# A change to a kernel

A Trainium2 kernel in Tile for eight cores. Each change is traced through the code before it is run; then its result is given, and at the end why.

## The inputs

From the reference program:

~~~python
D_MODEL = 2048
BATCH = 1
SEQ = 512
DEPTH = 2
HEAD_DIM = 128
GRID_W = 64
NA_HEADS = 6
NA_WIN_H = 8
NA_WIN_W = 16
DN_HEADS = 6
DN_CONV = 5
DN_CHUNK = 64
MEM_HEADS = 4
MEM_LEN = 256
DIFF_HEADS = 6
DIFF_VDIM = 2 * HEAD_DIM
Q_BLOCK = 128
ROPE_THETA = 10000.0
EPS = 1e-6
N_EVEN = (DEPTH + 1) // 2
N_ODD = DEPTH // 2
NA_W = NA_HEADS * HEAD_DIM
DN_W = DN_HEADS * HEAD_DIM
MEM_W = MEM_HEADS * HEAD_DIM
DIFF_W = DIFF_HEADS * DIFF_VDIM
MIX_W = NA_W + DN_W + MEM_W
EVEN_IN = 4 * NA_W + 4 * DN_W + 4 * DN_HEADS + 2 * MEM_W
ODD_IN = 4 * DIFF_W + 2 * MEM_W
kernel_name = 'hybrid_grid_encoder_block'
_drawn_inputs = setup_float32
def setup_float32(seed: int = 0) -> dict:
    key = jax.random.key(0)
    keys = iter(jax.random.split(key, 40))
    def nrm(shape, scale):
        return jax.random.normal(next(keys), shape, jnp.float32) * scale
    def gain(shape):
        return 1.0 + nrm(shape, 0.05)
    D = D_MODEL
    return {
        'x': nrm((BATCH, SEQ, D), 1.0),
        'mem': nrm((BATCH, MEM_LEN, D), 1.0),
        'mem_norm_g': gain((D,)),
        'e_ln_g': gain((N_EVEN, D)),
        'e_w_in': nrm((N_EVEN, D, EVEN_IN), D ** -0.5),
        'e_w_mem_kv': nrm((N_EVEN, D, 2 * MEM_W), D ** -0.5),
        'e_w_out': nrm((N_EVEN, MIX_W, D), MIX_W ** -0.5),
        'na_q_norm': gain((N_EVEN, HEAD_DIM)),
        'na_k_norm': gain((N_EVEN, HEAD_DIM)),
        'na_rpb': nrm((N_EVEN, NA_HEADS, 2 * NA_WIN_H - 1, 2 * NA_WIN_W - 1), 0.1),
        'dn_conv_w': nrm((N_EVEN, DN_CONV, 3 * DN_W), DN_CONV ** -0.5),
        'dn_a_log': jnp.log(jax.random.uniform(next(keys), (N_EVEN, 2, DN_HEADS), jnp.float32, 1.0, 16.0)),
        'dn_dt_bias': nrm((N_EVEN, 2, DN_HEADS), 0.1),
        'dn_out_norm': gain((N_EVEN, HEAD_DIM)),
        'e_mem_q_norm': gain((N_EVEN, HEAD_DIM)),
        'e_mem_k_norm': gain((N_EVEN, HEAD_DIM)),
        'o_ln_g': gain((N_ODD, D)),
        'o_w_in': nrm((N_ODD, D, ODD_IN), D ** -0.5),
        'o_w_mem_kv': nrm((N_ODD, D, 2 * MEM_W), D ** -0.5),
        'o_w_out': nrm((N_ODD, MIX_W, D), MIX_W ** -0.5),
        'df_q_norm': gain((N_ODD, HEAD_DIM)),
        'df_k_norm': gain((N_ODD, HEAD_DIM)),
        'df_lambda': nrm((N_ODD, 4, HEAD_DIM), 0.1),
        'df_subln': gain((N_ODD, DIFF_VDIM)),
        'o_mem_q_norm': gain((N_ODD, HEAD_DIM)),
        'o_mem_k_norm': gain((N_ODD, HEAD_DIM)),
    }
def setup_float32(seed=0):
    import zlib
    import numpy as np
    out = dict(_drawn_inputs(seed))
    spreads = {}
    factors = {'mem_norm_g': 8.0,
     'na_q_norm': 8.0,
     'na_k_norm': 8.0,
     'na_rpb': 8.0,
     'dn_dt_bias': 8.0,
     'dn_out_norm': 2.832,
     'e_mem_q_norm': 8.0,
     'e_mem_k_norm': 8.0,
     'df_q_norm': 3.924,
     'df_k_norm': 3.598,
     'df_subln': 12.436,
     'o_mem_q_norm': 8.0,
     'o_mem_k_norm': 8.0}
    for name, (base, spread) in spreads.items():
        noise = np.random.default_rng([zlib.crc32(name.encode()), seed]).standard_normal(out[name].shape)
        drawn = base * np.exp(spread * noise) if base else spread * noise
        out[name] = __import__('jax').numpy.asarray(drawn.astype(out[name].dtype))
    for name, factor in factors.items():
        out[name] = (out[name] * factor).astype(out[name].dtype)
    return out
def setup_inputs():
    return {k: jnp.asarray(v).astype(jnp.bfloat16) for k, v in setup_float32(0).items()}
~~~

## The kernel

This version passes the check below. Parts that the changes do not touch are left out, as marked.

~~~python
import math
import contextlib
import numpy as np
import ml_dtypes
import concourse.bass as bass
from concourse.replica_groups import get_cc_xor_peer_info
from concourse import mybir
BF = mybir.dt.bfloat16
F32 = mybir.dt.float32
HF = mybir.dt.float16
AF = mybir.ActivationFunctionType
OP = mybir.AluOpType
AX = mybir.AxisListType
EPS = 1e-6
NW = (0, 0, 66, 14)
D, T, HD = 2048, 512, 128
NEG = -1e30
SC = HD ** -0.5
LAM_INIT = 0.8 - 0.6 * math.exp(-0.3 * 1)
# ... lines 20 to 135 left out
class _Order:
# ... lines 137 to 141 left out
    def run(self, gens):
        q = [[g, []] for g in gens]
        while q:
            pick, best = None, None
            for e in q:
                if any(isinstance(n, str) and n not in self.ev for n in e[1]):
                    continue
                r = max([self.c.ready(n) for n in e[1] if not isinstance(n, str)] + [0.0])
                if r <= self.c.free["pe"] + 0.1:
                    pick = e
                    break
                if best is None or r < best[0]:
                    best = (r, e)
            if pick is None:
                pick = best[1]
            try:
                y = next(pick[0])
                pick[1] = list(y) if isinstance(y, (list, tuple)) else [y]
            except StopIteration:
                q.remove(pick)
def kernel(tc, ins, outs):
# ... lines 163 to 165 left out
    PE, V, A, G, SP = [_Eng(e, n, clk) for e, n in ((nc.tensor, "pe"), (nc.vector, "v"), (nc.scalar, "a"), (nc.gpsimd, "g"), (nc.sync, "sp"))]
# ... lines 167 to 171 left out
    d_uf = nc.inline_tensor(C["uf"], name="c_uf")
    d_sel = nc.inline_tensor(C["sel"], name="c_sel")
    d_coh = nc.inline_tensor(C["coh"], name="c_coh")
    pid = nc.partition_id()
# ... lines 176 to 178 left out
    w0 = kview(ins["e_w_in"][0])
# ... lines 180 to 184 left out
    with es:
        cp = es.enter_context(tc.sbuf_pool(name="cp", bufs=1))
# ... lines 187 to 190 left out
        def psf(tag="ps", shape=(128, 512), dt=F32):
            t_ = ps.tile(list(shape), dt, name="pst_" + tag, tag=tag, bufs=NB[tag])
            h = hist[tag]
            nm = t_[:].tensor.name
            if len(h) >= NB[tag]:
                h.sort(key=lambda k: clk.last.get(k, 1e9))
                clk.tm[nm] = clk.last.get(h.pop(0), 0.0) + 0.1
            h.append(nm)
            return t_
        def pst16(tag="ps"):
            return psf(tag, (128, 1024), HF)
        xr = cp.tile([128, 4, D], BF, name="xr")
        hx = cp.tile([128, 8, 2 * T + 8], HF, name="hx")
        W2 = cp.tile([128, 16, 4, 256], BF, name="W2")
        mixall = cp.tile([128, 8, 2, T], HF, name="mixall")
        hT2 = hx
        mine2 = cp.tile([128, 2 * T + 8], HF, name="mine2")
        mine = mine2[:, 0:2 * T].rearrange("p (a f) -> p a f", a=2)
        x1b = cp.tile([128, 2, T], HF, name="x1b")
        xown = cp.tile([128, 4, 256], BF, name="xown")
        oall = hx[:].bitcast(BF).rearrange("p r f -> p (r f)")[:, 0:8192].rearrange("p (t r f) -> p t r f", t=4, r=8)
        Wo = [xr[:, 2 * i:2 * i + 2, :].rearrange("p b d -> p (b d)").rearrange("p (k f) -> p k f", k=16) for i in range(2)]
        cbf = cp.tile([128, C["cbf"].shape[1]], BF, name="cbf")
        cmk = cp.tile([128, 512], BF, name="cmk")
        chf = cp.tile([128, C["chf"].shape[1]], HF, name="chf")
        cid = cp.tile([128, 128], BF, name="cid")
        idf = cp.tile([128, 128], F32, name="idf")
        uf = cp.tile([128, 4, 128], F32, name="uf")
        sel = cp.tile([128, 6], F32, name="sel")
        rowsE = cp.tile([16, 128], BF, name="rowsE")
        rowsA = cp.tile([37, 128], BF, name="rowsA")
        rowsB = cp.tile([11, 128], BF, name="rowsB")
        coh = cp.tile([62, 191], BF, name="coh")
        rp = cp.tile([16, 62], BF, name="rp")
        cols = cp.tile([128, 64], F32, name="cols")
# ... lines 226 to 230 left out
        identh = cp.tile([128, 128], HF, name="identh")
        ident = identh[:]
        hh = pid % 6
        xb = x.rearrange("(b p) d -> p b d", p=128)
        abv = cp.tile([128, 2, 12], BF, name="abv")
        V.memset(rp[:], 0.0)
        SP.dma_start(out=cid[:], in_=d_cid[:, :])
        for cb in range(4):
            SP.dma_start(out=xr[:, :, cb * 512:(cb + 1) * 512], in_=xb[:, :, cb * 512:(cb + 1) * 512])
        G.dma_start(out=sel[:], in_=d_sel[bass.ds(pid, 1), :, :].rearrange("c p n -> (c p) n"))
        G.dma_start(out=abv[:, 0, :], in_=ins["dn_a_log"][0].rearrange("a b -> (a b)").partition_broadcast(128))
        G.dma_start(out=abv[:, 1, :], in_=ins["dn_dt_bias"][0].rearrange("a b -> (a b)").partition_broadcast(128))
        A.dma_start(out=rowsE[:], in_=ins["e_ln_g"][0].rearrange("(k p) -> k p", p=128))
# ... lines 244 to 248 left out
        rpb = ins["na_rpb"][0][bass.ds(hh, 1), :, :].rearrange("h r e -> (h r) e")
        for j in (1, 0, 2):
            row(A, rowsA, 16, f"conv{j}", ins["dn_conv_w"][0][:, bass.ds(hh * 128 + j * 768, 128)], 5)
        row(A, rowsA, 16, "mem_g", ins["mem_norm_g"].rearrange("(k p) -> k p", p=128), 16)
        for nm in ["na_q_norm", "na_k_norm", "dn_out_norm", "e_mem_q_norm", "e_mem_k_norm", "o_mem_k_norm"]:
            row(G, rowsA, 16, nm, ins[nm][:, :], 1)
        G.dma_start(out=rp[0:15, 0:31], in_=rpb)
        G.dma_start(out=rp[1:16, 31:62], in_=rpb)
        G.dma_start(out=coh[:], in_=d_coh[:, :])
        for nm in ["df_q_norm", "df_k_norm", "o_mem_q_norm"]:
            row(G, rowsB, 53, nm, ins[nm][:, :], 1)
        row(G, rowsB, 53, "subln", ins["df_subln"][0].rearrange("(k p) -> k p", p=128), 2)
        row(G, rowsB, 53, "lam", ins["df_lambda"][0], 4)
        row(G, rowsB, 53, "o_ln", ins["o_ln_g"][0].rearrange("(c k p) -> c k p", p=128, k=2)[bass.ds(pid, 1), :, :].rearrange("c k p -> (c k) p"), 2)
        ones = cp.tile([128, 128], BF, name="ones")
        V.memset(ones[:], 1.0)
        epsT = cp.tile([128, 1], F32, name="epsT")
        V.memset(epsT[:], EPS)
        lnsc = cp.tile([128, 1], F32, name="lnsc")
# ... lines 268 to 270 left out
        G.tensor_copy(out=idf[:], in_=identb)
        tp = psf("ps", (128, 1024), BF)
        PE.transpose(tp[:, :16], rowsE[:, :], identb[:16, :16])
        V.tensor_copy(cols[:, 0:16], tp[:, :16])
        def col(name, k=0):
            return cols[:, R[name] + k:R[name] + k + 1]
# ... lines 277 to 283 stand in the diff
            if eng is A:
                A.activation(junk[:], src, AF.Square, accum_out=ss[:, hf, tb:tb + 1])
            else:
                V.scalar_tensor_tensor(out=junk[:], in0=src, scalar=1.0, in1=src, op0=OP.mult, op1=OP.mult, accum_out=ss[:, hf, tb:tb + 1])
        def xpose(xt, k, nb, tags=TAGS):
            p = psf(tags[k % len(tags)], (128, 1024), BF)
            for b in range(nb):
                PE.transpose(p[:, b * 128:(b + 1) * 128], xt[:, b, k * 128:(k + 1) * 128], identb)
            return p[:, :nb * 128]
        rcT = cp.tile([128, 4], F32, name="rcT")
# ... lines 294 to 300 stand in the diff
            V.tensor_copy(rcb[:, :nb, :], rc_[:].unsqueeze(2).to_broadcast([128, nb, 128]))
            return rc_, rcb
        def rowbc(rcb, nb, nm):
            pr = psf("iv")
            for tb in range(nb):
                PE.matmul(pr[:, tb * 128:(tb + 1) * 128], lhsT=rcb[:, tb, :], rhs=ident, start=(tb == 0), stop=(tb == nb - 1))
            Rb_ = cp.tile([128, nb * 128], F32, name="Rb" + nm) if nb == 2 else RbT
            A.copy(Rb_[:], pr[:, :nb * 128])
            return Rb_
        def xprep():
# ... lines 311 to 323 stand in the diff
            V.tensor_copy(cols[:, 16:53], tp[:, :37])
            for i, nm in enumerate(["na_q_norm", "e_mem_q_norm"]):
                V.tensor_scalar(out=gs[:, i:i + 1], in0=col(nm), scalar1=SC, scalar2=None, op0=OP.mult)
        def proj(wslice, hs, n=T, tag="pj", ko=range(16)):
            m = 16 * len(hs)
            yield [wslice(0)]
            p = psf(tag)
# ... lines 331 to 335 left out
        def rms_bc(srcs, n, count, bias_exp=None, dt=F32, sc=0.25, tg=("f32", 4)):
            sqs_ = []
            for s in srcs:
                sq = wk.tile([128, T], HF, name="sq", bufs=2) if tg[0] == "f32" else wk.tile([128, T], HF, name="sq", tag="sqd", bufs=1)
                A.activation(sq[:, :n], s, AF.Square, scale=sc)
                sqs_.append(sq)
            yield [sq[:] for sq in sqs_]
            p = psf()
# ... lines 344 to 346 left out
            A.activation(l[:, :n], p[:, :n], AF.Ln, scale=1.0 / (count * sc * sc), bias=epsT[:])
            r = l if dt == F32 else wk.tile([128, T], dt, name="rbcb", bufs=1)
            if bias_exp is None:
                A.activation(r[:, :n], l[:, :n], AF.Exp, scale=-0.5)
            else:
                A.activation(r[:, :n], l[:, :n], AF.Exp, scale=-0.5, bias=bias_exp)
            return r
        def silu_to(dst, src, gain=None, tg=("f32", 4)):
            e = wk.tile([128, T], F32, name="sge", tag=tg[0], bufs=tg[1])
            A.activation(e[:], src, AF.Exp, scale=-1.0)
            A.activation(e[:], e[:], AF.Ln, bias=1.0)
            A.activation(e[:], e[:], AF.Exp, scale=-1.0)
# ... lines 359 to 370 left out
        def softmax(sp, n, dst, mul=None):
            m = wk.tile([128, 1], F32, name="smm", bufs=4)
            V.tensor_reduce(out=m[:], in_=sp, axis=AX.X, op=OP.max, negate=True)
            e = wk.tile([128, T], HF, name="sme", bufs=3)
            s = wk.tile([128, 1], F32, name="sms", bufs=4)
            A.activation(e[:, :n], sp, AF.Exp, bias=m[:], accum_out=s[:])
# ... lines 377 to 387 left out
        gs = cp.tile([128, 3], F32, name="gs")
# ... lines 389 to 397 left out
        def mem_kv(ly, mTs, rm, Rm, Wk, Wv, KT, Vm):
# ... lines 399 to 401 left out
            for mb in range(2):
                p = psf("pj")
                for k in range(16):
                    PE.matmul(p[:, :256], lhsT=mTs[0](k)[:, mb * 128:(mb + 1) * 128], rhs=Wv[:, k, :], start=(k == 0), stop=(k == 15))
                    if k % 4 == 3 and k < 15:
                        yield []
                A.activation(Vm[:, mb, :], p[:, :256], AF.Copy, scale=rm[:, mb:mb + 1])
        def mem_attn(groups, qT, sg, KT, Vm):
# ... lines 410 to 412 left out
            def finish():
                a, qb, gi, Pt = pend.pop(0)
                ga, qbs, dst, cb = groups[gi]
                transpose_probs(Pt, 2, PTs[gi], qb - qbs[0])
                if qb == qbs[-1]:
# ... lines 418 to 420 left out
                    op = psf("iv")
# ... lines 422 to 424 left out
                    if cb:
                        cb()
            for a, qb, gi in steps:
                if gi not in PTs:
                    PTs[gi] = wk.tile([128, 4, T], HF, name="PT")
                sp = psf("sc")
# ... lines 431 to 439 left out
        KT2 = cp.tile([128, 2, 256], HF, name="KT2")
        Vm2 = cp.tile([128, 2, 256], HF, name="Vm2")
        def keep_warm(src, n):
            if n == 0:
                return
            p = psf("sc")
            for _ in range(n):
                PE.matmul(p[:], lhsT=src[:, 0:128], rhs=src, start=True, stop=True)
        with tc.If(pid < 6) as cmp:
            with tc.sbuf_pool(name="a0", bufs=1) as ap:
                Wj = {}
                mixw = mixall[:].bitcast(BF).rearrange("p r a f -> p (r a f)").rearrange("p (i k n) -> p i k n", i=4, k=16)
                def ldw(nm, j):
                    if len(Wj) in (1, 2, 3, 4):
                        Wj[nm] = mixw[:, len(Wj) - 1]
# ... lines 455 to 466 stand in the diff
                for j in range(4):
                    SP.dma_start(out=W2[:, :, j, :], in_=w2[:, :, bass.ds(pid * 256 + j * 1536, 256)])
                SP.dma_start(out=chf[:], in_=d_chf[:, :])
                T2 = ap.tile([128, 16, 64], BF, name="T2")
                def gen_t2():
                    yield [cbf[:], rp[:], coh[:]]
                    tp = psf("ps", (128, 1024), BF)
                    PE.transpose(tp[:62, :16], rp[:, :], identb[:16, :16])
                    rpT = ap.tile([62, 16], BF, name="rpT")
                    V.tensor_copy(rpT[:], tp[:62, :16])
                    yield [rpT[:]]
                    for e8 in range(2):
                        pb = psf()
                        for e in range(32):
                            ee = e8 * 32 + e
                            PE.matmul(pb[:].rearrange("p (e r) -> p e r", r=16)[:, e, :], lhsT=coh[:, 63 - ee:191 - ee], rhs=rpT[:], start=(e == 0), stop=(e == 31))
                        V.tensor_tensor(out=T2[:, :, e8 * 32:(e8 + 1) * 32].rearrange("p r e -> p e r"), in0=pb[:].rearrange("p (e r) -> p e r", r=16),
                                        in1=cmask[:, e8 * 32:(e8 + 1) * 32].unsqueeze(2).to_broadcast([128, 32, 16]), op=OP.add)
# ... lines 485 to 491 stand in the diff
                    ab = ap.tile([128, 4], F32, name="ab")
# ... lines 493 to 498 stand in the diff
                    G.memset(cpad[j][:], 0.0)
                rcx, rcb = rstd(ssx, 4, "x")
                H = [H2]
                S = _Order(clk)
                rbx = {}
                raw = [ap.tile([128, T], HF, name=f"raw{j}") for j in range(3)]
# ... lines 505 to 508 left out
                vt = ap.tile([128, 4, 128], HF, name="vt")
                ba = ap.tile([128, 4, 24], F32, name="ba")
# ... lines 511 to 520 left out
                def dconv(nm, j):
# ... lines 522 to 524 left out
                    p2 = psf()
                    for t in range(5):
                        PE.matmul(p2[:], lhsT=dg[:, j * 5 + t, :], rhs=cpad[j][:, t:t + T], start=(t == 0), stop=(t == 4))
                    silu_to(raw[j][:], p2[:])
                def tok(src_, dst_):
                    p = pst16()
                    for b in range(4):
# ... lines 532 to 544 stand in the diff
                    bs = ap.tile([128, 4, 4], F32, name="bs")
                    V.tensor_reduce(out=bs[:].rearrange("p b t -> p (b t)"), in_=tmp[:], axis=AX.X, op=OP.add)
                    A.activation(beta[:], bs[:, :, 0:2], AF.Exp, scale=-1.0)
                    V.tensor_scalar(out=beta[:], in0=beta[:], scalar1=1.0, scalar2=None, op0=OP.add)
                    V.reciprocal(beta[:], beta[:])
                    V.tensor_scalar(out=nbeta[:], in0=beta[:], scalar1=-1.0, scalar2=None, op0=OP.mult)
                    z = ap.tile([128, 4, 2], F32, name="z")
                    V.tensor_tensor(out=z[:], in0=bs[:, :, 2:4], in1=ab[:, 2:4].unsqueeze(1).to_broadcast([128, 4, 2]), op=OP.add)
                    az = ap.tile([128, 4, 2], F32, name="az")
                    V.scalar_tensor_tensor(out=az[:], in0=z[:], scalar=-1.0, in1=z[:], op0=OP.mult, op1=OP.max)
                    A.activation(az[:], az[:], AF.Exp, scale=-1.0)
                    A.activation(az[:], az[:], AF.Ln, bias=1.0)
                    V.scalar_tensor_tensor(out=z[:], in0=z[:], scalar=0.0, in1=az[:], op0=OP.max, op1=OP.add)
                    g = ap.tile([128, 4, 2], F32, name="g")
                    V.scalar_tensor_tensor(out=g[:], in0=z[:], scalar=-1.0, in1=ea[:].unsqueeze(1).to_broadcast([128, 4, 2]), op0=OP.mult, op1=OP.mult)
                    gbs = []
                    for d in range(2):
                        gb = ap.tile([128, 4, 128], F32, name=f"gb{d}", tag=("A1" if d == 0 else "R1"))
                        G.tensor_copy(out=gb[:], in_=g[:, :, d].unsqueeze(2).to_broadcast([128, 4, 128]))
                        gbs.append(gb)
                    yield [g[:]]
                    pc = psf()
                    for d in range(2):
                        PE.matmul(pc[:, d * 4:d * 4 + 4], lhsT=uf[:, d, :], rhs=g[:, :, d], start=(d == 0), stop=(d == 1))
                    V.tensor_copy(Gc[:].rearrange("p d b -> p (d b)"), pc[:, :8])
                    pgs = []
                    yield [gbs[0][:], uf[:]]
                    for d in range(2):
                        gb = gbs[d]
                        pg = psf("iv")
                        for b in range(4):
                            PE.matmul(pg[:, b * 128:(b + 1) * 128], lhsT=gb[:, b, :], rhs=uf[:, d, :], start=(b == 0), stop=False, skip_group_check=True)
                        eg = ap.tile([128, T], HF, name=f"egb{d}", tag="B", bufs=6)
                        A.activation(eg[:], pg[:], AF.Exp)
# ... lines 579 to 582 left out
                    for d in range(2):
                        gb, pg = gbs[d], pgs[d]
                        yield [EGB[d][:]]
                        un = uf[:, 2 + d, :]
                        for b in range(4):
                            PE.matmul(pg[:, b * 128:(b + 1) * 128], lhsT=un, rhs=gb[:, b, :], start=False, stop=(b == 3), skip_group_check=True)
                        for kind in (0, 1):
                            ex = wk.tile([128, 4, 128], F32, name="ex", tag="f32", bufs=4)
                            V.scalar_tensor_tensor(out=ex[:], in0=pg[:].rearrange("p (b i) -> p b i", b=4), scalar=0.0,
                                                   in1=msk[:, kind * 2 + d, :].unsqueeze(1).to_broadcast([128, 4, 128]),
                                                   op0=(OP.min if kind == 0 else OP.max), op1=OP.add)
                            t_ = ap.tile([128, 4, 128], HF, name=f"E{kind}{d}", tag="B", bufs=6)
                            A.activation(t_[:], ex[:], AF.Exp, scale=(1.0 if kind == 0 else -1.0))
                            (ET if kind == 0 else E).append(t_)
                    A.activation(ge[:], Ge[:], AF.Exp)
                    V.tensor_tensor(out=kds[:], in0=Ge[:], in1=Gc[:], op=OP.subtract)
                    A.activation(kds[:], kds[:], AF.Exp)
                    A.activation(bg[:], Gc[:], AF.Exp)
# ... lines 601 to 606 stand in the diff
                    for j in (1, 0, 2):
                        for t in range(5):
                            G.tensor_scalar(out=dg[:, j * 5 + t, :], in0=identb, scalar1=col(f"conv{j}", t), scalar2=None, op0=OP.mult)
                    yield [rcb[:]]
                    rbx[0] = rowbc(rcb, 4, "x")
                    yield from dconv("dk", 1)
                    rk = yield from rms_bc([raw[1][:]], T, 1.0, dt=HF, sc=1.0)
# ... lines 614 to 616 left out
                    S.set("kt")
                    yield ["E"]
                    pm = psf()
# ... lines 620 to 630 left out
                    for d in range(2):
                        DTp.append(psf("iv"))
                        for b in range(4):
                            PE.matmul(DTp[d][:, b * 128:(b + 1) * 128], lhsT=ident, rhs=ident, start=(b == 0), stop=(b == 3), skip_group_check=True)
                    for l in range(7):
                        Ps = []
                        for d in range(2):
                            yield [Am[d][:]] if l == 0 else [DTs[d][:]]
                            pp = psf()
# ... lines 640 to 643 left out
                            V.tensor_tensor(out=P_[:], in0=pp[:].rearrange("p (b i) -> p b i", b=4),
                                            in1=lvm[:, l, d, :].unsqueeze(1).to_broadcast([128, 4, 128]), op=OP.mult)
                            Ps.append(P_)
                        for d in range(2):
                            if l > 0:
# ... lines 649 to 653 left out
                                nD = ap.tile([128, T], HF, name=f"D{d}", bufs=2)
# ... lines 655 to 659 left out
                        for d in range(2):
                            P_ = Ps[d]
                            yield [P_[:]] + ([] if l == 0 else [Ds[d][:]])
                            for b in range(4):
                                s_ = slice(b * 128, (b + 1) * 128)
                                PE.matmul(DTp[d][:, s_], lhsT=(ident if l == 0 else Ds[d][:, s_]), rhs=P_[:, b, :], start=False, stop=(b == 3), skip_group_check=True)
# ... lines 666 to 669 left out
                    S.set("inv")
                def gen_dk2():
# ... lines 672 to 674 left out
                    for d in range(2):
                        uw = ap.tile([128, 4, 256], HF, name=f"uw{d}", tag=("A" if d == 0 else "A1"))
                        yield [DTs[d][:], RHS[d][:]]
                        for hf in range(2):
                            p = psf()
                            for bb in range(2):
                                b = hf * 2 + bb
                                PE.matmul(p[:, bb * 256:(bb + 1) * 256], lhsT=DTs[d][:, b * 128:(b + 1) * 128], rhs=RHS[d][:, b, :], start=(bb == 0), stop=(bb == 1))
                            if hf == 0:
# ... lines 684 to 708 left out
                    for step in range(3):
# ... lines 710 to 725 left out
                        if step == 0:
                            for b in range(4):
                                for d in range(2):
                                    PE.matmul(op[:, b * 128:(b + 1) * 128], lhsT=UW[d][:, b, 0:128], rhs=qkT[d][:, b, :], start=first, stop=False, skip_group_check=True)
                                    first = False
                        for d, n2, S_ in new:
                            yield [S_[:], PT_[d][:]]
                            PE.matmul(op[:, n2 * 128:(n2 + 1) * 128], lhsT=S_[:], rhs=PT_[d][:, n2 * 128:(n2 + 1) * 128], start=False,
                                      stop=(step == 2 and d == 1), skip_group_check=True)
                    rdn = yield from rms_bc([op[:]], T, HD, sc=1.0, tg=("dnt", 1))
# ... lines 736 to 739 left out
                def gen_dqv():
                    yield from dconv("dq", 0)
                    rq = yield from rms_bc([raw[0][:]], T, 1.0, bias_exp=lnsc[:], dt=HF, sc=1.0)
                    V.tensor_tensor(out=qhT[:], in0=raw[0][:], in1=rq[:], op=OP.mult)
                    yield ["E", "kt", qhT[:]]
                    pq = psf()
                    for b in range(4):
                        s_ = slice(b * 128, (b + 1) * 128)
                        PE.matmul(pq[:, s_], lhsT=khT[:, s_], rhs=qhT[:, s_], start=(b == 0), stop=(b == 3))
                    for d in range(2):
                        t_ = ap.tile([128, 4, 128], HF, name=f"qkT{d}")
                        V.tensor_tensor(out=t_[:].rearrange("p b i -> p (b i)"), in0=pq[:], in1=ET[d][:].rearrange("p b i -> p (b i)"), op=OP.mult)
                        qkT.append(t_)
                        t_ = ap.tile([128, T], HF, name=f"qdT{d}")
                        G.tensor_tensor(out=t_[:], in0=qhT[:], in1=EGB[d][:], op=OP.mult)
                        qdT.append(t_)
                    S.set("q")
                def gen_dv():
                    yield from dconv("dv", 2)
                    yield ["E", "kt", raw[2][:]]
                    tok(raw[2][:], vv)
                    for d in range(2):
                        rh = ap.tile([128, 4, 256], HF, name=f"rhs{d}", tag=f"R{d}")
                        kd = ap.tile([128, 4, 128], HF, name=f"kd{d}")
                        G.tensor_tensor(out=rh[:, :, 0:128], in0=vv[:], in1=beta[:, :, d].unsqueeze(2).to_broadcast([128, 4, 128]), op=OP.mult)
                        G.tensor_tensor(out=rh[:, :, 128:256], in0=kt[:], in1=bg[:, d, :].unsqueeze(2).to_broadcast([128, 4, 128]), op=OP.mult)
                        G.tensor_tensor(out=kd[:], in0=kt[:], in1=kds[:, d, :].unsqueeze(2).to_broadcast([128, 4, 128]), op=OP.mult)
                        RHS.append(rh); KD.append(kd)
                    S.set("rhs")
                qT = ap.tile([128, T], HF, name="naq")
                kT = ap.tile([128, T], HF, name="nak")
                def gen_nq():
                    yield from qknorm(lambda k: Wj["nq"][:, k, :], H, rbx, gs[:, 0:1], qT[:])
                    S.set("nq")
                def gen_na():
                    yield from qknorm(lambda k: Wj["nk"][:, k, :], H, rbx, col("na_k_norm"), kT[:])
                    S.set("nk")
                    yield ["nq", "nk", "t2", qT[:], kT[:], T2[:]]
                    PT = wk.tile([128, 4, T], HF, name="PT")
                    prev = []
                    for qb in range(4):
                        sp = psf("sc")
                        PE.matmul(sp[:], lhsT=qT[:, qb * 128:(qb + 1) * 128], rhs=kT[:], start=True, stop=False)
                        PE.matmul(sp[:], lhsT=identb, rhs=T2[:, 7 - 2 * qb:15 - 2 * qb, :].rearrange("p a b -> p (a b)"), start=False, stop=True)
                        Pt = wk.tile([128, T], HF, name="Pt", bufs=3)
                        softmax(sp[:], T, Pt[:])
                        prev.append((Pt, qb))
                        if qb:
                            yield [prev[0][0][:]]
                            pt_, q_ = prev.pop(0)
                            transpose_probs(pt_, 4, PT, q_)
                    yield [prev[0][0][:]]
                    transpose_probs(prev[0][0], 4, PT, 3)
                    yield [PT[:]]
                    on = psf("sc")
                    for kb in range(4):
                        PE.matmul(on[:], lhsT=vt[:, kb, :], rhs=PT[:, kb, :], start=(kb == 0), stop=(kb == 3))
                    yield ["sgn"]
                    V.tensor_tensor(out=mine[:, 0, :], in0=on[:], in1=sgn[:], op=OP.mult)
                def gen_gt():
                    yield from gate(sgn[:], lambda k: Wj["ng"][:, k, :], H, rbx)
                    S.set("sgn")
# ... lines 802 to 808 stand in the diff
                c = pid % 2
                with tc.manual_schedule(engines=ORD):
                    xprep()
                    colsA()
                mr = ap.tile([128, 2, D], BF, name="mr")
                mb_ = mem.rearrange("(b p) d -> p b d", p=128)
                SP.dma_start(out=mr[:], in_=mb_)
                Wq = ap.tile([128, 16, 256], BF, name="mWq", tag="mW", bufs=4)
                Wg = ap.tile([128, 16, 256], BF, name="mWg", tag="mW", bufs=4)
                SP.dma_start(out=Wq[:], in_=w0[:, :, bass.ds(c * 256 + 6168, 256)])
                SP.dma_start(out=Wg[:], in_=w0[:, :, bass.ds(c * 256 + 6680, 256)])
                Wkv = []
                for ly in range(2):
                    if ly == 0:
                        a_ = ap.tile([128, 16, 256], BF, name="mWk", tag="mW", bufs=4)[:]
                        b_ = ap.tile([128, 16, 256], BF, name="mWv", tag="mW", bufs=4)[:]
                    else:
                        a_, b_ = W2[:, :, 2, :], W2[:, :, 3, :]
                    SP.dma_start(out=a_, in_=wkv[ly][:, :, bass.ds(c * 256, 256)])
                    SP.dma_start(out=b_, in_=wkv[ly][:, :, bass.ds(c * 256 + 512, 256)])
                    Wkv.append((a_, b_))
                for j in range(2):
                    SP.dma_start(out=W2[:, :, j, :], in_=w2[:, :, bass.ds(c * 256 + 6144 + j * 512, 256)])
# ... lines 832 to 838 left out
                with contextlib.nullcontext():
                    rcx6, rcb = rstd(ssx, 4, "x6")
# ... lines 841 to 843 left out
                    def gen_prep():
                        yield [rcb[:]]
                        rbx6[0] = rowbc(rcb, 4, "x6")
                        S.set("rb")
                        for k in range(16):
                            yield []
                            p = xpose(xr, k, 4, TAGS[:3])
                            V.scalar_tensor_tensor(out=hlo[:, k, :], in0=p, scalar=col("e_ln", k), in1=H2(k), op0=OP.mult, op1=OP.subtract)
                        S.set("lo")
                        for tb in range(2):
                            for hf in range(2):
                                sumsq(mr, ssm, tb, hf, D // 2, A)
                        for k in range(16):
                            yield [mr[:]]
                            p = xpose(mr, k, 2, TAGS[:3])
                            A.activation(memT[:, k, :], p, AF.Copy, scale=col("mem_g", k))
                            V.scalar_tensor_tensor(out=memL[:, k, :], in0=p, scalar=col("mem_g", k), in1=memT[:, k, :], op0=OP.mult, op1=OP.subtract)
# ... lines 861 to 864 left out
                        S.set("mem")
                    S = _Order(clk)
                    H = [H2, lambda k: hlo[:, k, :]]
# ... lines 868 to 877 left out
                    def gen_g():
                        for a in range(2):
                            yield from gate(sg[:, a, :], lambda k: Wg[:, k, a * 128:(a + 1) * 128], H[:1], rbx6)
                        S.set("g")
# ... lines 882 to 884 left out
                    S.run([gen_prep(), gen_m(), gen_g()])
# ... lines 886 to 889 left out
        V.tensor_scalar(out=gs[:, 2:3], in0=col("o_mem_q_norm"), scalar1=SC, scalar2=None, op0=OP.mult)
        SP.dma_start(out=xown[:], in_=xb[:, :, bass.ds(pid * 256, 256)])
# ... lines 892 to 899 left out
        with tc.collective(replica_groups=GRP, shared_outs=[mixall[:]], sems=2) as cc0:
            for ai in range(2):
                cc0.remote_dma_broadcast_einops(mixall[:, :, ai, :], mine[:, ai, :], remote_sem=cc0.sems[ai], repeat="R p f -> S p R f")
# ... lines 903 to 908 left out
        with tc.collective(replica_groups=GRP, shared_outs=[hT2[:]], sems=3) as cc:
            pss = psf()
            sqs = []
            po = [psf("pj") for _ in range(2)]
            for a in range(2):
                for tb in range(4):
                    PE.matmul(po[a][:, tb * 128:(tb + 1) * 128], lhsT=xown[:, tb, a * 128:(a + 1) * 128], rhs=identb, start=(tb == 0), stop=False)
            for a in range(2):
# ... lines 917 to 922 left out
                cc.remote_dma_broadcast_einops(hT2[:, :, s_], mine2[:, s_], remote_sem=cc.sems[a], repeat="R p f -> S p R f")
                sq = wk.tile([128, T], BF, name="sq", bufs=2)
# ... lines 925 to 927 left out
            for tb in range(4):
                for a in range(2):
                    PE.matmul(pss[:, tb:tb + 1], lhsT=sqs[a][:, tb * 128:(tb + 1) * 128], rhs=ones[:, 0:1], start=(tb == 0 and a == 0), stop=(tb == 3 and a == 1))
            sqv = mine2[:, 2 * T:2 * T + 8].bitcast(BF)
            V.tensor_copy(sqv[:, 0:4], pss[:, 0:4])
            V.tensor_tensor(out=sqv[:, 4:8], in0=pss[:, 0:4], in1=sqv[:, 0:4], op=OP.subtract)
            cc.remote_dma_broadcast_einops(hT2[:, :, 2 * T:2 * T + 8], mine2[:, 2 * T:2 * T + 8], remote_sem=cc.sems[2], repeat="R p f -> S p R f")
# ... lines 935 to 939 left out
        def rstd1():
            rc8 = cp.tile([128, 2, 4], F32, name="rc8")
            V.tensor_reduce(out=rc8[:].rearrange("p a b -> p (a b)"), in_=hT2[:, :, 2 * T:2 * T + 8].bitcast(BF).rearrange("p r t -> p t r"), axis=AX.X, op=OP.add)
            return rstd(rc8, 4, "1")
        H = [H2]
        KO = list(range(0, 16, 2)) + list(range(1, 16, 2))
        with tc.collective(replica_groups=GRP, shared_outs=[mix1], sems=2) as cc2:
            def send(hf):
                cc2.remote_dma_broadcast_einops(mix1[:, hf], mine1[:, hf], remote_sem=cc2.sems[hf], repeat="R p a f -> S p R a f")
            with tc.If(pid >= 6) as cmp:
                with tc.sbuf_pool(name="b1", bufs=1) as ap:
# ... lines 951 to 954 left out
                    S = _Order(clk)
# ... lines 956 to 963 left out
                    def gen_g2():
                        for a in range(2):
                            yield from gate(sg[:, a, :], lambda k: W2[:, k, 1, a * 128:(a + 1) * 128], H, rb1, ko=KO)
                        S.set("g")
                    with contextlib.nullcontext():
                        S.run([gen_q(), gen_g2()])
                    keep_warm(mine1[:, 1, 0:2, :].rearrange("p a f -> p (a f)"), NW[2])
            with cmp.Else():
                with tc.sbuf_pool(name="b0", bufs=1) as ap:
                    lam = ap.tile([128, 2], F32, name="lam")
                    l0 = R["lam"]
# ... lines 975 to 985 stand in the diff
                    V.tensor_scalar(out=gsub[:], in0=cols[:, R["subln"]:R["subln"] + 2], scalar1=1.0 - LAM_INIT, scalar2=None, op0=OP.mult)
                    QK = [ap.tile([128, T], HF, name=f"QK{i}") for i in range(4)]
                    Vd = ap.tile([128, 4, 256], HF, name="Vd")
                    rc, rcb = rstd1()
                    rb1 = [None]
                    sg = ap.tile([128, 2, T], HF, name="dsg")
                    S = _Order(clk)
                    def qk_first(i):
                        if i == 2:
                            yield ["e0"]
                        p = psf("pj")
                        for n_, k in enumerate(KO):
                            PE.matmul(p[:], lhsT=W2[:, k, i // 2, (i % 2) * 128:(i % 2 + 1) * 128], rhs=H2(k), start=(n_ == 0), stop=(n_ == 15))
                            if n_ == 7:
                                S.set(f"e{i}")
# ... lines 1001 to 1006 stand in the diff
                        yield []
                        j, a = i // 2, i % 2
                        gcol = gq[:] if j == 0 else col("df_k_norm")
                        yb = ap.tile([128, T], HF, name="dyb", bufs=2)
                        yield from qknorm(lambda k: W2[:, k, j, a * 128:(a + 1) * 128], H, rb1, gcol, yb[:], ko=KO, pre=(qk_first(i) if i in (0, 2) else None))
                        yield [yb[:]]
                        pp = psf()
                        PE.matmul(pp[:], lhsT=perm, rhs=yb[:], start=True, stop=True)
                        t1 = ap.tile([128, T], HF, name="rt1", bufs=2)
                        G.tensor_tensor(out=t1[:], in0=yb[:], in1=cosT, op=OP.mult)
                        t2 = ap.tile([128, T], HF, name="rt2", bufs=2)
                        V.tensor_tensor(out=t2[:], in0=pp[:], in1=sinT, op=OP.mult)
                        V.tensor_tensor(out=QK[i][:], in0=t1[:], in1=t2[:], op=OP.add)
                        S.set(f"qk{i}")
                    def gen_v():
                        for a in range(2):
                            yield from gate(sg[:, a, :], lambda k: W2[:, k, 3, a * 128:(a + 1) * 128], H, rb1, gsub[:, a:a + 1], ko=KO)
                        S.set("g")
                        for b in range(4):
                            p = psf("pj")
                            for k in range(16):
                                PE.matmul(p[:, :256], lhsT=H2(k)[:, b * 128:(b + 1) * 128], rhs=W2[:, k, 2, :], start=(k == 0), stop=(k == 15))
                                if k % 4 == 3 and k < 15:
                                    yield []
                            A.activation(Vd[:, b, :], p[:, :256], AF.Copy, scale=rc[:, b:b + 1])
                        S.set("v")
                    PTh = [wk.tile([128, 4, T], HF, name="PT") for _ in range(2)]
                    def gen_att():
                        yield ["qk0", "qk1", "qk2", "qk3"] + [t_[:] for t_ in QK]
                        prev = []
                        for qb in range(5):
                            if qb < 4:
                                es_ = []
                                for m in range(2):
                                    sp = psf("sc")
                                    PE.matmul(sp[:], lhsT=QK[m][:, qb * 128:(qb + 1) * 128], rhs=QK[2 + m][:], start=True, stop=True)
                                    es_.append(softmax(sp[:], T, None, mul=(None if m == 0 else nlam[:])))
# ... lines 1044 to 1046 left out
                                V.scalar_tensor_tensor(out=Pt[:], in0=e1[:], scalar=s1[:], in1=e0[:], op0=OP.mult, op1=OP.add)
                                prev.append((Pt, qb))
                            if qb > 0:
# ... lines 1050 to 1052 left out
                                if q_ % 2:
                                    S.set(f"pt{q_ // 2}")
                    def gen_out(h):
                        yield ["v", f"pt{h}", PTh[h][:]]
                        hs_ = slice(h * 256, (h + 1) * 256)
                        po = psf("iv")
                        for a in range(2):
                            for kb in range(4):
                                PE.matmul(po[:, a * 256:(a + 1) * 256], lhsT=Vd[:, kb, a * 128:(a + 1) * 128], rhs=PTh[h][:, kb, 0:256],
                                          start=(kb == 0 and a == 0), stop=(kb == 3), skip_group_check=True)
                        r = yield from rms_bc([po[:, 0:256], po[:, 256:512]], 256, 256)
                        y = wk.tile([128, T], F32, name="dy", tag="f32", bufs=4)
                        V.tensor_tensor(out=y[:].rearrange("p (a f) -> p a f", a=2), in0=po[:].rearrange("p (a f) -> p a f", a=2),
                                        in1=r[:, 0:256].unsqueeze(1).to_broadcast([128, 2, 256]), op=OP.mult)
# ... lines 1067 to 1069 left out
                    with contextlib.nullcontext():
                        S.run([gen_out(0), gen_out(1), gen_att(), qk_one(0), qk_one(2), qk_one(1), qk_one(3), gen_v()])
                    keep_warm(mine1[:, 0, 0:2, :].rearrange("p a f -> p (a f)"), NW[3])
            for hf in range(2):
                cc2.wait_inc(cc2.sems[hf], 16, acquire=[mix1[:, hf]])
        om = xown
        with tc.collective(replica_groups=GRP, shared_outs=[oall], sems=4) as cc:
            for tb in range(4):
                s_ = slice(tb * 128, (tb + 1) * 128)
                hf, o_ = tb // 2, (tb % 2) * 128
                p = psf("pj")
# ... lines 1081 to 1091 left out
            for arm in tc.SwitchCoreId([ET_.Pool], n=256):
                me = arm.logical % 8
                to0 = [get_cc_xor_peer_info(arm.logical - me + r, r, node_id_4=arm.node_id_4) for r in range(8)]
                if me == 0:
                    cc.wait_entry_barrier(synchronizes=[oall])
                    inc = sum(bin(to0[r].peer_dma_mask).count("1") for r in range(1, 8))
                    for tb in range(4):
                        cc.wait_inc(cc.sems[tb], inc, acquire=[oall[:, tb, 1:8, :]])
                else:
                    for tb in range(4):
                        cc.remote_dma(oall[:, tb, me, :], om[:, tb, :], remote_sem=cc.sems[tb], pid=to0[me].peer_pid,
# ... lines 1103 to 1111 left out
~~~

## The check

Each version is built for the chip and then run in the instruction-level simulator with its race detector on. The run must end, and the outputs must be finite and agree with the reference within bounds. A version can fail by a data race, a semaphore race, a deadlock, NaN or inf, wrong values, a read of memory that it has not written, or a refusal by the build. The simulator fills memory that was never written with NaN and refuses most reads of bytes that still belong to an earlier tile. Tile gives a tile its slot at its first write; tiles of one tag take their slots in the order in which the code first writes them, while other ready work may be reordered; a deadlock over slots is found when the kernel is built.

## Change 1, to the kernel above

~~~diff
--- before.py
+++ after.py
@@ -277,7 +277,7 @@
         def H2(k):
             return hx[:, k // 2, (k % 2) * T:(k % 2 + 1) * T]
         TAGS = ["iv", "ps", "sc", "pj"]
-        ssx = cp.tile([128, 2, 4], F32, name="ssx")
+        ssx = cp.tile([128, 4, 4], F32, name="ssx")
         def sumsq(xt, ss, tb, hf, n, eng):
             junk = wk.tile([128, n], BF, name="junk", tag="f32", bufs=4)
             src = xt[:, tb, hf * n:(hf + 1) * n]
@@ -294,7 +294,7 @@
         RbT = cp.tile([128, T], F32, name="RbT")
         def rstd(ss, nb, nm):
             rc_ = cp.tile([128, nb], F32, name="rc" + nm) if nb == 2 else rcT
-            V.tensor_tensor(out=rc_[:], in0=ss[:, 0, :], in1=ss[:, 1, :], op=OP.add)
+            V.tensor_reduce(out=rc_[:], in_=ss[:].rearrange("p c t -> p t c"), axis=AX.X, op=OP.add)
             A.activation(rc_[:], rc_[:], AF.Ln, scale=1.0 / D, bias=epsT[:])
             A.activation(rc_[:], rc_[:], AF.Exp, scale=-0.5)
             rcb = wk.tile([128, 4, 128], HF, name="rcb", tag="f32", bufs=4)
@@ -311,13 +311,12 @@
             for cb in range(4):
                 for k in range(cb * 4, cb * 4 + 4):
                     p = xpose(xr, k, 4)
-                    if k % 2:
+                    if k % 4 == 3:
                         A.activation(H2(k), p, AF.Copy, scale=col("e_ln", k))
                     else:
                         V.tensor_scalar(out=H2(k), in0=p, scalar1=col("e_ln", k), scalar2=None, op0=OP.mult)
-            for tb in range(4):
-                for hf in range(2):
-                    sumsq(xr, ssx, tb, hf, D // 2, A if tb % 2 else V)
+                for tb in range(4):
+                    sumsq(xr, ssx, tb, cb, 512, V if tb == 3 else A)
         def colsA():
             tp = psf("ps", (128, 1024), BF)
             PE.transpose(tp[:, :37], rowsA[:, :], identb[:37, :37])
@@ -455,12 +454,13 @@
                     else:
                         Wj[nm] = ap.tile([128, 16, 128], BF, name="W" + nm, tag="Wj", bufs=3)[:]
                     SP.dma_start(out=Wj[nm], in_=w0[:, :, bass.ds(pid * 128 + j * 768, 128)])
+                Wba = ap.tile([128, 16, 24], BF, name="Wba")
+                Wv = ap.tile([128, 16, 128], BF, name="Wv")
+                SP.dma_start(out=Wba[:], in_=w0[:, :, 6144:6168])
+                ldw("dk", 5)
                 SP.dma_start(out=uf[:, 0:2], in_=d_uf[:, :, :])
-                Wv = ap.tile([128, 16, 152], BF, name="Wv")
-                SP.dma_start(out=Wv[:, :, 128:152], in_=w0[:, :, 6144:6168])
-                SP.dma_start(out=Wv[:, :, 0:128], in_=w0[:, :, bass.ds(pid * 128 + 2 * 768, 128)])
-                ldw("dk", 5)
                 SP.dma_start(out=cmk[:], in_=d_cmk[:, :])
+                SP.dma_start(out=Wv[:], in_=w0[:, :, bass.ds(pid * 128 + 2 * 768, 128)])
                 SP.dma_start(out=cbf[:], in_=d_cbf[:, :])
                 for nm, j in [("dq", 4), ("dv", 6), ("nq", 0), ("nk", 1), ("ng", 3), ("dg", 7)]:
                     ldw(nm, j)
@@ -485,7 +485,6 @@
                     S.set("t2")
                 with tc.manual_schedule(engines=ORD):
                     xprep()
-                    V.tensor_scalar(out=uf[:, 2:4, :], in0=uf[:, 0:2, :], scalar1=-1.0, scalar2=None, op0=OP.mult)
                     tmp2 = ap.tile([128, 4, 6], F32, name="batmp2")
                     V.tensor_tensor(out=tmp2[:], in0=abv[:].rearrange("p a (t h) -> p (a t) h", h=6),
                                     in1=sel[:].unsqueeze(1).to_broadcast([128, 4, 6]), op=OP.mult)
@@ -493,6 +492,7 @@
                     V.tensor_reduce(out=ab[:], in_=tmp2[:], axis=AX.X, op=OP.add)
                     ea = ap.tile([128, 2], F32, name="ea")
                     A.activation(ea[:], ab[:, 0:2], AF.Exp)
+                G.tensor_scalar(out=uf[:, 2:4, :], in0=uf[:, 0:2, :], scalar1=-1.0, scalar2=None, op0=OP.mult)
                 dg = ap.tile([128, 15, 128], BF, name="dg", tag="A")
                 cpad = [ap.tile([128, T + 4], HF, name=f"cpad{j}") for j in range(3)]
                 for j in range(3):
@@ -532,13 +532,12 @@
                         PE.transpose(p[:, b * 128:(b + 1) * 128], src_[:, b * 128:(b + 1) * 128], ident)
                     V.tensor_copy(dst_[:].rearrange("p b c -> p (b c)"), p[:, :512])
                 def gen_gates():
-                    yield [Wv[:]]
+                    yield [Wba[:]]
+                    p = psf("sc")
                     for b in range(4):
-                        p = psf("iv" if b % 2 else "sc")
                         for k in range(16):
-                            PE.matmul(p[:, :152], lhsT=H2(k)[:, b * 128:(b + 1) * 128], rhs=Wv[:, k, :], start=(k == 0), stop=(k == 15))
-                        A.activation(vt[:, b, :], p[:, :128], AF.Copy, scale=rcx[:, b:b + 1])
-                        V.tensor_scalar(out=ba[:, b, :], in0=p[:, 128:152], scalar1=rcx[:, b:b + 1], scalar2=None, op0=OP.mult)
+                            PE.matmul(p[:, b * 24:(b + 1) * 24], lhsT=H2(k)[:, b * 128:(b + 1) * 128], rhs=Wba[:, k, :], start=(b == 0 and k == 0), stop=(k == 15), skip_group_check=True)
+                    V.tensor_tensor(out=ba[:], in0=p[:, 0:96].rearrange("p (b n) -> p b n", b=4), in1=rcx[:].unsqueeze(2).to_broadcast([128, 4, 24]), op=OP.mult)
                     tmp = ap.tile([128, 16, 6], F32, name="batmp")
                     V.tensor_tensor(out=tmp[:], in0=ba[:].rearrange("p b (t h) -> p (b t) h", h=6),
                                     in1=sel[:].unsqueeze(1).to_broadcast([128, 16, 6]), op=OP.mult)
@@ -601,6 +600,15 @@
                     V.tensor_tensor(out=bg[:], in0=bg[:], in1=beta[:].rearrange("p b d -> p d b"), op=OP.mult)
                     S.set("E")
                 fin = []
+                def gen_nv():
+                    yield [Wv[:]]
+                    p = psf("sc")
+                    for b in range(4):
+                        for k in range(16):
+                            PE.matmul(p[:, b * 128:(b + 1) * 128], lhsT=H2(k)[:, b * 128:(b + 1) * 128], rhs=Wv[:, k, :], start=(b == 0 and k == 0), stop=(k == 15), skip_group_check=True)
+                            if k % 8 == 7:
+                                yield []
+                    V.tensor_tensor(out=vt[:], in0=p[:].rearrange("p (b n) -> p b n", b=4), in1=rcx[:].unsqueeze(2).to_broadcast([128, 4, 128]), op=OP.mult)
                 def gen_dk():
                     yield [rowsA[:]]
                     colsA()
@@ -802,7 +810,7 @@
                     yield from gate(sgd[:], lambda k: Wj["dg"][:, k, :], H, rbx, col("dn_out_norm"))
                     S.set("sgd")
                 with contextlib.nullcontext():
-                    S.run([gen_dk(), gen_gates(), gen_dqv(), gen_dv(), gen_nq(), gen_t2(), gen_na(), gen_dk2(), gen_gt()])
+                    S.run([gen_dk(), gen_gates(), gen_dqv(), gen_nv(), gen_dv(), gen_nq(), gen_t2(), gen_na(), gen_dk2(), gen_gt()])
                 keep_warm(mine[:, 1, :], NW[1])
         with cmp.Else():
             with tc.sbuf_pool(name="a1", bufs=1) as ap:
@@ -975,11 +983,7 @@
                     V.tensor_tensor(out=lam[:], in0=cols[:, l0:l0 + 4:2], in1=cols[:, l0 + 1:l0 + 4:2], op=OP.mult)
                     onef = ap.tile([128, 128], F32, name="onef")
                     V.memset(onef[:], 1.0)
-                    pl = psf()
-                    PE.matmul(pl[:, 0:2], lhsT=onef[:], rhs=lam[:], start=True, stop=True)
-                    A.activation(lam[:], pl[:, 0:2], AF.Exp)
                     nlam = ap.tile([128, 1], F32, name="nlam")
-                    V.scalar_tensor_tensor(out=nlam[:], in0=lam[:, 1:2], scalar=-LAM_INIT, in1=lam[:, 0:1], op0=OP.add, op1=OP.subtract)
                     gq = ap.tile([128, 1], F32, name="gq")
                     V.tensor_scalar(out=gq[:], in0=col("df_q_norm"), scalar1=SC, scalar2=None, op0=OP.mult)
                     gsub = ap.tile([128, 2], F32, name="gsub")
@@ -1001,6 +1005,10 @@
                                 yield ["e2"]
                                 if i == 0:
                                     rb1[0] = rowbc(rcb, 4, "1")
+                                    pl = psf()
+                                    PE.matmul(pl[:, 0:2], lhsT=onef[:], rhs=lam[:], start=True, stop=True)
+                                    A.activation(lam[:], pl[:, 0:2], AF.Exp)
+                                    V.scalar_tensor_tensor(out=nlam[:], in0=lam[:, 1:2], scalar=-LAM_INIT, in1=lam[:, 0:1], op0=OP.add, op1=OP.subtract)
                         yield []
                         return p
                     def qk_one(i):
~~~

### Trace

1. Hunks in order.
   - `ssx` grows from [128,2,4] to [128,4,4] F32.
   - `rstd` replaces an add of two rows with a `tensor_reduce` over `"p c t -> p t c"`.
   - `xprep` sends only `k % 4 == 3` to A, and runs `sumsq(xr, ssx, tb, cb, 512, ...)` inside the `cb` loop (tag `f32`, 4 slots).
   - `Wv` [128,16,152] becomes `Wba` [128,16,24] plus `Wv` [128,16,128]. The SP queue order changes.
   - The negation of `uf` leaves V and the manual schedule for G after it.
   - `gen_gates` uses one `sc` tile, columns 0:96, and no longer writes `vt`.
   - New `gen_nv` writes `vt` from one `sc` tile of 512 columns, and is fourth in `S.run`.
   - The `pl` matmul, its Exp and `nlam` move from b0's setup into `qk_first(0)`.

2. `ssx` coverage. `sumsq` takes `src = xt[:, tb, hf*n:(hf+1)*n]`.
   - With hf=cb=0, n=512: columns 0:512 into `ssx[:,0,tb]`. cb=2: columns 1024:1536 into `ssx[:,2,tb]`. cb=3: columns 1536:2048 into `ssx[:,3,tb]`.
   - tb runs 0..3 each time, so all 16 cells are written and 2048 columns are covered once.
   - The accumulator target keeps the form `ss[:, hf, tb:tb + 1]`.

3. Other callers of `rstd`.
   - `rc8` is [128,2,4]; its view is [128,4,2] and reduces to [128,4], matching `rcT`.
   - `ssx` gives [128,4,4] to [128,4], in both arms, since both call `xprep()`.
   - `ssm` is filled with tb, hf in 0..1. Its allocation is left out; the old add of `ss[:, 0, :]` into a two-column `rc_` requires a last size of 2, and the reduce gives the same sum if the middle size is 2. The printed writes use exactly two rows.
   - Output and visible inputs are F32, so no low-precision sum appears.

4. Could `junk` slots lock the manual schedule? Per cb there are four junk tiles: A, A, A, V. Each has one writer and no later reader. At cb=1 the first junk waits for an instruction earlier in program order, and with every engine in program order no wait points forward. PSUM tiles from `xpose` are each drained by the next A or V instruction, also earlier than their reuse. No cycle.

5. Weight loads. `Wba` reads 6144:6168, 24 columns; `Wv` reads `pid*128 + 2*768`, 128 columns. These are the old two pieces. Bytes per partition: 16·24·2 + 16·128·2 = 768 + 4096 = 4864, equal to 16·152·2. `ldw("dk", 5)` is still the first `ldw`, so `len(Wj)` is 0 and the tag `Wj` still gets dk, ng, dg: three tiles in three slots. `ssx` adds 32 bytes, which is small.

6. `uf[:, 2:4]` on G. Input and output are F32 in SBUF, which GpSimd may touch, and G already runs `tensor_scalar` for `dg`. The write is traced before `S.run`, and the first reader is `un = uf[:, 2 + d, :]` in `gen_gates`. The DMA into `uf[:, 0:2]` is traced earlier too. Tile adds the semaphores for both edges. Does anything in the manual block read 2:4? Besides `xprep()`, which does not touch `uf`, the printed lines there form `tmp2`, `ab`, `ea` only.

7. Gate PSUM groups. `p[:, b*24:(b+1)*24]`, `start=(b == 0 and k == 0)`.
   - b=0,k=0 clears the bank's bits on all four quadrants and overwrites 0:24. k=1..15 add.
   - b=1,k=0 has no start. Columns 24:48 have clear bits, so it overwrites; then it adds.
   - b=3 ends at column 96 in the same way.
   - The Trainium skill, on PSUM, gives this as a valid idiom: `first_mm` only on the first matmul in the bank, with disjoint columns.
   - No second start falls in the tile, and `skip_group_check=True` covers the group check, as in the `po` tile of `gen_out`.
   - The drain has one PSUM input and `rcx` [128,4] broadcast to [128,4,24]; `ba` is [128,4,24]. Same values as the old per-b scaling.

8. `gen_nv` PSUM. b=0 covers 0:128, b=2 covers 256:384, b=3 ends at 512: exactly one 2 KiB bank of F32. It yields after k=7 and k=15, eight times, while its group stays open. Other generators can start matmuls meanwhile, but into other live tiles, and two live tiles never share a bank, so their starts do not clear these bits.

9. Can holding an `sc` slot over yields deadlock? The size of `NB["sc"]` is left out. The remaining matmuls of `gen_nv` need only `H2`, `Wv` and their own tile, and the drain needs `rcx` and `vt`. None needs another `sc` tile. `gen_gates` takes its `sc` tile and drains it with no yield between. Outside `manual_schedule`, ready work such as the pending matmuls may also be issued ahead. The tile's release therefore depends on nothing behind it.

10. Who writes `vt` before `gen_na` reads it? The read is `PE.matmul(on[:], lhsT=vt[:, kb, :], ...)`. No event is set by `gen_nv`, and before that read `gen_na` names only "nq", "nk", "t2" and some tiles. If `gen_nv` were traced later, the read would meet unwritten bytes. Follow `_Order.run`.
   - At the start every entry has an empty list and r=0, so each runs to its first yield when the scan, which begins again at the head after every pick, first reaches it. `gen_nv` stops at `[Wv[:]]`; `gen_nq` and `gen_na` go through `qknorm` to a projection whose `proj` yields `[wslice(0)]`, on `Wj["nq"]` and `Wj["nk"]`.
   - SP issues `Wv`, then `cbf`, dq, dv, nq, nk. The clock's DMA model is left out, but a queue served in issue order makes `Wv` ready no later than nq.
   - When nq is ready by `r <= free + 0.1`, `gen_nv` is ready too and stands earlier in the list, so it is picked. When nothing is ready, the smallest r wins, which is again `Wv`.
   - After that each `yield []` gives r=0, and the only entries ahead are dk, gates and dqv. They may interleave, but nq, t2 and na stand behind `gen_nv`.
   - `gen_na` needs "nq", so `vt` is fully traced before its reader. The order is by priority, not by event, yet it holds under that queue model.

11. Does the earlier start of `gen_gates` upset `iv`? Its two `pg` tiles are held over yields, and `rowbc` in `gen_dk` takes one `iv`. `gen_dk` stands first and waits for `rcb`, made on V before `ba` and `g`, so `rowbc` normally comes first. If `rowsA` were late and the order flipped, the `pg` matmuls depend on `gbs` and `uf`, not on `rowbc`, so the slots still free.

12. `nlam`. Its readers are the softmax `mul=nlam[:]` and possibly unseen lines in `gen_att`, which starts with "qk0". "qk0" is set at the end of `qk_one(0)`, which runs `qk_first(0)` through `pre`, so `nlam` is written before. At n_=7, i=0 sets e0 and waits for e2; `qk_first(2)` waits for e0, then sets e2 at its own n_=7. Both finish. `lam` and `onef` are written in setup. `pl` takes a fresh `ps` tile, drained at once, in a bank different from the open `pj` tile, so its start leaves that group intact.

13. Weighing. Shapes, bytes, PSUM bits and slots close. The riskiest new access is the read of `vt` in `gen_na`, with no event behind it. It is closed by the list position of `gen_nv()` ahead of `gen_nq()`, together with `Wv` loading before nq on SP. The remaining doubt is the unseen clock and `NB`. The forecast is that the version passes.

Verdict before the run: it passes the check (chance of passing: 86 in 100).

### Result

The version passed the check.

## Why change 1 passed

A near version produced NaN or inf:

~~~text
concourse.bass_interp.WorkerFailure: Worker process crashed during simulation: 1 (exit code 1), 2 (exit code 1), 3 (exit code 1), 4 (exit code 1), 5 (exit code 1), 6 (exit code 1)
Worker 1 raised bass_rust.NonfiniteError: dt.float32@pst_ps_2695_set:[[512, 128], [1, 2]]_acted has 256 nonfinite elements, 100%
(The other workers' errors are in this exception's `raised`, and on stderr.)
~~~

From that version to this one:

~~~diff
--- before.py
+++ after.py
@@ -1006,8 +1006,8 @@
                                 if i == 0:
                                     rb1[0] = rowbc(rcb, 4, "1")
-                                pl = psf()
-                                PE.matmul(pl[:, 0:2], lhsT=onef[:], rhs=lam[:], start=True, stop=True)
-                                A.activation(lam[:], pl[:, 0:2], AF.Exp)
-                                V.scalar_tensor_tensor(out=nlam[:], in0=lam[:, 1:2], scalar=-LAM_INIT, in1=lam[:, 0:1], op0=OP.add, op1=OP.subtract)
+                                    pl = psf()
+                                    PE.matmul(pl[:, 0:2], lhsT=onef[:], rhs=lam[:], start=True, stop=True)
+                                    A.activation(lam[:], pl[:, 0:2], AF.Exp)
+                                    V.scalar_tensor_tensor(out=nlam[:], in0=lam[:, 1:2], scalar=-LAM_INIT, in1=lam[:, 0:1], op0=OP.add, op1=OP.subtract)
                         yield []
                         return p
~~~

The change could most easily have broken at the moved λ block in `qk_first`. That block is not idempotent: it sums `lam` over partitions with `onef`, then overwrites its own input with `A.activation(lam[:], pl[:, 0:2], AF.Exp)`. It must therefore run exactly once.

`qk_first` is used twice, `pre=(qk_first(i) if i in (0, 2) else None)`, and both passes get beyond `yield ["e2"]`. The indentation under `if i == 0:` keeps the block to the first of them. `gen_att` waits for "qk0", so `nlam` is written before it is read.

The near version had the block one level out, so it ran for i=0 and again for i=2. After the first run, all 128 partitions of `lam` hold the same exponential in each of its two columns. `df_lambda` is drawn at scale 0.1 with no extra factor, so each sum of 128 products is near 0 (spread about 0.11) and its exponential is near 1. The second matmul gives about 128, and exp(128) exceeds fp32's range (exp overflows near 88.7).

The message fits. It names a `pst_ps` tile after an activation, with pattern `[[512, 128], [1, 2]]`, which is 128 × 2 = 256 elements, all nonfinite: the shape of `pl[:, 0:2]`. Six workers failed, as many as there are cores in the arm with pid below 6. The rule comes from the code.

On a chip. No chip run of this version is shown, and a pass in the simulator leaves that open.

The trace in hindsight. The forecast was right. Step 12 comes nearest: it places the writing of `nlam` before "qk0" and finds `lam` and `onef` filled in setup. It never asks how often the in-place Exp runs, so the guard `if i == 0:` goes unnamed, and step 13 calls the `vt` read the riskiest access instead. Steps 9, 10 and 13 rest on the unseen `NB` and clock model, and step 3 on the unseen allocation of `ssm`; the pass settles these doubts for this build.

To carry over. When a block that overwrites its own input moves from straight-line setup into a generator used for several indices, count its executions and find the guard that keeps them to one.
